# A change to a kernel

A Trainium2 kernel in Tile. Each change is traced through the code before it is run; then its result is given, and at the end why.

## The inputs

From the reference program:

~~~python
D_MODEL = 2048
BATCH = 1
SEQ = 256
DEPTH = 1
DEC_BATCH = 8
DEC_SEQ = 4
PAST_LEN = 2048
PAGE_SIZE = 128
POOL_WINDOWS = (2, 4, 8, 16)
N_POOL_GROUPS = len(POOL_WINDOWS)
POOL_GROUP = D_MODEL // 16
POOL_WIDTH = N_POOL_GROUPS * POOL_GROUP
POOL_BUF = max(POOL_WINDOWS) - 1
CONV_WIDTH = D_MODEL // 2
CONV_K = 3
CONV_BUF = CONV_K - 1
CHUNK = 128
N_SGU_GROUPS = 4
SGU_GROUP = D_MODEL // 16
SGU_WIDTH = N_SGU_GROUPS * SGU_GROUP
N_BRANCH = 3
D_FF = 4 * D_MODEL
N_MOD = 6
EPS = 1e-6
OFF_POOL = 0
OFF_CONV = OFF_POOL + POOL_WIDTH
OFF_SGU = OFF_CONV + 3 * CONV_WIDTH
OFF_GATE = OFF_SGU + 2 * SGU_WIDTH
N_IN = OFF_GATE + N_BRANCH * D_MODEL
kernel_name = "hybrid_pool_conv_sgu_decoder_step"
_drawn_inputs = setup_inputs
def setup_inputs(seed: int = 0) -> dict:
    key = jax.random.key(seed)
    ks = jax.random.split(key, 24)
    f32 = jnp.float32
    nrm = lambda k, shape, s: jax.random.normal(k, shape, f32) * s
    return {
        "x_prompt": nrm(ks[0], (BATCH, SEQ, D_MODEL), 1.0),
        "x_sample": nrm(ks[1], (DEC_BATCH, DEC_SEQ, D_MODEL), 1.0),
        "state_pool": nrm(ks[2], (DEPTH, DEC_BATCH, POOL_BUF, POOL_WIDTH), 1.0),
        "state_conv": nrm(ks[3], (DEPTH, DEC_BATCH, CONV_BUF, CONV_WIDTH), 1.0),
        "c_prompt": nrm(ks[4], (BATCH, D_MODEL), 1.0),
        "c_sample": nrm(ks[5], (DEC_BATCH, D_MODEL), 1.0),
        "norm1": 1.0 + nrm(ks[6], (DEPTH, D_MODEL), 0.05),
        "norm2": 1.0 + nrm(ks[7], (DEPTH, D_MODEL), 0.05),
        "w_ada": nrm(ks[8], (DEPTH, D_MODEL, N_MOD * D_MODEL), 0.5 * D_MODEL ** -0.5),
        "b_ada": nrm(ks[9], (DEPTH, N_MOD * D_MODEL), 0.02),
        "w_in": nrm(ks[10], (DEPTH, D_MODEL, N_IN), D_MODEL ** -0.5),
        "w_pool_grp": nrm(ks[11], (DEPTH, N_POOL_GROUPS, POOL_GROUP, POOL_GROUP), POOL_GROUP ** -0.5),
        "pool_scale": 1.0 + nrm(ks[12], (DEPTH, POOL_WIDTH), 0.1),
        "w_conv": nrm(ks[13], (DEPTH, CONV_K, CONV_WIDTH), CONV_K ** -0.5),
        "sgu_norm": 1.0 + nrm(ks[14], (DEPTH, SGU_WIDTH), 0.05),
        "w_sgu": nrm(ks[15], (DEPTH, N_SGU_GROUPS, CHUNK, CHUNK), CHUNK ** -0.5),
        "b_sgu": 1.0 + nrm(ks[16], (DEPTH, N_SGU_GROUPS, CHUNK), 0.1),
        "w_br_pool": nrm(ks[17], (DEPTH, POOL_WIDTH, D_MODEL), POOL_WIDTH ** -0.5),
        "w_br_conv": nrm(ks[18], (DEPTH, CONV_WIDTH, D_MODEL), CONV_WIDTH ** -0.5),
        "w_br_sgu": nrm(ks[19], (DEPTH, SGU_WIDTH, D_MODEL), SGU_WIDTH ** -0.5),
        "w_out": nrm(ks[20], (DEPTH, D_MODEL, D_MODEL), D_MODEL ** -0.5),
        "w_ff1": nrm(ks[21], (DEPTH, D_MODEL, D_FF), D_MODEL ** -0.5),
        "w_ff2": nrm(ks[22], (DEPTH, D_FF, D_MODEL), D_FF ** -0.5),
        "final_norm": 1.0 + nrm(ks[23], (D_MODEL,), 0.05),
    }
def setup_inputs(seed=0):
    import zlib
    import numpy as np
    out = dict(_drawn_inputs(seed))
    spreads = {}
    factors = {'pool_scale': 3.845, 'b_sgu': 4.886, 'norm2': 3.189}
    for name, (base, spread) in spreads.items():
        noise = np.random.default_rng([zlib.crc32(name.encode()), seed]).standard_normal(out[name].shape)
        drawn = base * np.exp(spread * noise) if base else spread * noise
        out[name] = __import__('jax').numpy.asarray(drawn.astype(out[name].dtype))
    for name, factor in factors.items():
        out[name] = (out[name] * factor).astype(out[name].dtype)
    return out
~~~

## The kernel

This version passes the check below. Parts that the changes do not touch are left out, as marked.

~~~python
from contextlib import ExitStack
import concourse.bass as bass
import concourse.tile as tile
from concourse import mybir
from concourse.masks import make_identity
from concourse._compat import with_exitstack
F32 = mybir.dt.float32
F32R = mybir.dt.float32r
AF = mybir.ActivationFunctionType
ALU = mybir.AluOpType
AX = mybir.AxisListType
P = 128
D = 2048
KT = D // P
TP = 256
NS = 8
TS = 4
T = TP + NS * TS
NSEQ = NS + 1
TU = T + NSEQ + 1
# ... lines 21 to 26 left out
def decoder_step(ctx: ExitStack, tc: tile.TileContext, A: dict, O: dict):
    nc = tc.nc
    V, S, G, PE = nc.vector, nc.scalar, nc.gpsimd, nc.tensor
    const = ctx.enter_context(tc.tile_pool(name="const", bufs=1))
# ... lines 31 to 33 left out
    actp = ctx.enter_context(tc.tile_pool(name="actp", bufs=16))
    gp = ctx.enter_context(tc.tile_pool(name="gp", bufs=11))
    sp = ctx.enter_context(tc.tile_pool(name="sp", bufs=2))
    psA = ctx.enter_context(tc.tile_pool(name="psA", bufs=6, space=bass.MemoryType.PSUM))
    psB = ctx.enter_context(tc.tile_pool(name="psB", bufs=2, space=bass.MemoryType.PSUM))
    def raw(shape=(P, 2, 512)):
        return rawp.tile(list(shape), F32, tag="raw", name="raw")
    def gtile(shape=(P, 4, T)):
        return gp.tile(list(shape), F32, tag="g", name="g")
    def atile(dt=F32R, shape=(P, 4, TU)):
        return actp.tile(list(shape), dt, tag="act", name="act")
    def bankA():
        return psA.tile([P, 512], F32, tag="acc", name="acc")
    def bankB():
        return psB.tile([P, 512], F32, tag="misc", name="misc")
    c72 = gtile((P, 256))[0:72]
    nc.sync.dma_start(out=c72[0:8, :], in_=A["c_prompt"].rearrange("o (i f) -> (o i) f", f=256))
    nc.sync.dma_start(out=c72[8:72, :], in_=A["c_sample"].rearrange("n (i f) -> (n i) f", f=256))
    xs = []
    for tt, (src, rows) in enumerate(((A["x_prompt"][0, 0:128, :], 128), (A["x_prompt"][0, 128:256, :], 128),
                                      (A["x_sample"].rearrange("n t d -> (n t) d"), 32))):
# ... lines 55 to 73 stand in the diff
    V.memset(ones, 1.0)
    th = gtile((P, 256))[0:72]
    S.activation(out=th, in_=c72, func=AF.Tanh, scale=0.5)
    V.scalar_tensor_tensor(out=th, in0=th, scalar=1.0, in1=c72, op0=ALU.add, op1=ALU.mult)
    V.tensor_scalar_mul(th, th, 0.5)
    cT = const.tile([P, KT, 32], F32, name="cT")
    V.memset(cT, 0.0)
    cps = bankB()
    for hf in range(2):
        PE.transpose(out=cps[:, hf * 72:hf * 72 + 72], in_=th[:, hf * P:(hf + 1) * P], identity=ident[:72, :72])
    V.tensor_copy(out=cT.rearrange("p (i h) s -> p h i s", h=2)[:, :, :, 0:NSEQ],
                  in_=cps[:, 0:144].rearrange("p (h s i) -> p h i s", h=2, i=8))
    vT = const.tile([P, P + NB], F32, name="vT")
    def prep_vec():
        vps = bankB()
        PE.transpose(out=vps[:, 0:P], in_=vecA, identity=ident)
        PE.transpose(out=vps[:, P:P + NB], in_=vecB, identity=ident[:NB, :NB])
        V.tensor_copy(out=vT, in_=vps[:, 0:P + NB])
    bT, n1T, n2T = vT[:, 0:96], vT[:, 96:112], vT[:, 112:128]
    psT, wcT, fnT = vT[:, 128:132], vT[:, 132:156], vT[:, 156:172]
    H = [None] * 4
    st = {}
    mod = const.tile([P, 6, KT, NSEQ], F32, name="mod")
    def mod_rows(m, k0, n):
        dst = mod[:, m, k0:k0 + n, :]
        V.tensor_tensor(out=dst, in0=dst, in1=bT[:, m * 16 + k0:m * 16 + k0 + n].unsqueeze(2).broadcast_to([P, n, NSEQ]),
                        op=ALU.add)
# ... lines 101 to 105 left out
    class AdaFirst:
        nraw, early = 2, False
        def __init__(self, st, t0, nt, i):
            self.st, self.t0, self.nt, self.i = st, t0, nt, i
            self.nk = 8 // nt
        def load(self):
            self.w = []
            for m in range(2):
                w = raw((P, self.nk, self.nt * P))
                c0 = m * D + self.t0 * P
                r0 = self.i * self.nk * P
                nc.sync.dma_start(out=w, in_=A["w_ada"][0, r0:r0 + self.nk * P, c0:c0 + self.nt * P]
                                  .rearrange("(t p) n -> p t n", p=P))
                self.w.append(w)
        def split(self):
            pass
        def mm(self):
            if self.i == 0:
                self.st["acc"] = bankB()
            acc = self.st["acc"][:, 0:self.nt * P]
            for i in range(self.nk):
                kt = self.i * self.nk + i
                for m in range(2):
# ... lines 129 to 134 stand in the diff
                return [(1, lambda: self.finish(ev))]
            return []
        def finish(self, ev):
            t0, nt = self.t0, self.nt
            tp = bankB()
            for b in range(nt):
                PE.transpose(out=tp[:, b * P:(b + 1) * P], in_=ev[:, b * P:(b + 1) * P], identity=ident)
            tv = tp[:, 0:nt * P].rearrange("p (b m k s) -> p m b s k", b=nt, m=2, k=2)
            for m in range(2):
                V.tensor_reduce(out=mod[:, m, t0:t0 + nt, :], in_=tv[:, m, :, 0:NSEQ, :], axis=AX.X, op=ALU.add)
                mod_rows(m, t0, nt)
# ... lines 146 to 152 stand in the diff
    class Ada:
        nraw, early = 2, False
        def __init__(self, st, m, kt):
            self.st, self.m, self.kt = st, m, kt
        def load(self):
            self.w = []
            for hf in range(2):
                w = raw((P, 1024))
                c0 = self.m * D + hf * 1024
                nc.sync.dma_start(out=w, in_=A["w_ada"][0, self.kt * P:(self.kt + 1) * P, c0:c0 + 1024])
                self.w.append(w)
        def split(self):
            pass
        def mm(self):
            if self.kt == 0:
                self.st["acc"] = bankB()
            acc = self.st["acc"]
            for j in range(4):
                PE.matmul(out=acc[32 * j:32 * j + 32, :], lhsT=cT[:, self.kt, :],
                          rhs=self.w[j // 2][:, (j % 2) * 512:(j % 2 + 1) * 512],
                          start=self.kt == 0, stop=self.kt == KT - 1)
            if self.kt == KT - 1:
                ev = sp.tile([P, 512], F32, tag="ev", name="ev", bufs=1)
                S.copy(out=ev, in_=acc)
                return [(2, lambda: self.finish(ev))]
            return []
        def finish(self, ev):
            tp = bankB()
            for b in range(4):
                PE.transpose(out=tp[:, b * P:(b + 1) * P], in_=ev[:, b * P:(b + 1) * P], identity=ident)
            m = self.m
            V.tensor_copy(out=mod[:, m, :, :].rearrange("p (q b) s -> p q b s", b=4),
                          in_=tp.rearrange("p (b q s) -> p q b s", b=4, q=4)[:, :, :, 0:NSEQ])
            mod_rows(m, 0, KT)
    class Piece:
        nraw, early = 1, True
        def __init__(self, st, src, k0, n0, kts, rhs, first, last, done, width=T):
            self.st, self.src, self.k0, self.n0, self.width = st, src, k0, n0, width
            self.kts, self.rhs, self.first, self.last, self.done = kts, rhs, first, last, done
        def load(self):
# ... lines 193 to 200 left out
        def mm(self):
# ... lines 202 to 213 left out
            if self.last:
                hooks = self.done([a[:, 0:self.width] for a in self.st["acc"]]) or []
            return hooks
    def group(src, n0, kts, rhs, done, krow0=0, width=T):
        st = {}
        np_ = len(kts) // 2
        return [Piece(st, src, krow0 + i * 256, n0, kts[2 * i:2 * i + 2], rhs, i == 0, i == np_ - 1, done, width)
                for i in range(np_)]
    def chunked(src, n0, rhs, done, chunks):
        part = {}
        last = len(chunks) - 1
        def gather(c):
            def fn(ps):
                if c == 0:
                    part["t"] = atile(F32, (P, 4, T))
                t = part["t"]
                for b in range(4):
                    if c == 0:
                        S.copy(out=t[:, b, :], in_=ps[b])
# ... lines 233 to 248 stand in the diff
            return self.fn() or []
    def drive(items):
        pend = []
        nl = ns = held = 0
        for i, it in enumerate(items):
            while ns < min(len(items), i + LOOK_SPLIT):
                if nl == ns:
                    held += items[nl].nraw
                    items[nl].load()
                    nl += 1
                items[ns].split()
                if items[ns].early:
                    held -= items[ns].nraw
                ns += 1
                while nl < len(items) and held + items[nl].nraw <= RAW:
                    held += items[nl].nraw
                    items[nl].load()
                    nl += 1
            for h in it.mm():
                pend.append([h[0] + 1, h[1]])
# ... lines 269 to 286 left out
    def split_into(hi, lo, src, scale=None):
        if scale is None:
            S.copy(out=hi, in_=src)
            V.tensor_sub(out=lo, in0=src, in1=hi.bitcast(F32))
        else:
            S.mul(out=hi, in_=src, mul=scale)
            V.scalar_tensor_tensor(out=lo, in0=src, scalar=scale, in1=hi.bitcast(F32),
                                   op0=ALU.mult, op1=ALU.subtract)
    def split_act(src, scale=None):
        hi, lo = atile(), atile()
        split_into(hi[:, :, 0:T], lo[:, :, 0:T], src, scale)
        return hi, lo
    def rstd_of(out, ss, n, rows, name):
        v = sp.tile([P, out.shape[1]], F32, tag=name + "v", name=name + "v", bufs=1)
        t = sp.tile([P, out.shape[1]], F32, tag=name + "t", name=name + "t", bufs=1)
        v, t, out = v[:rows], t[:rows], out[:rows]
        V.tensor_scalar(out=v, in0=ss, scalar1=1.0 / n, scalar2=EPS, op0=ALU.mult, op1=ALU.add)
        S.activation(out=t, in_=v, func=AF.Sqrt)
        V.reciprocal(out=out, in_=t)
        V.tensor_mul(out=t, in0=out, in1=out)
        V.tensor_mul(out=t, in0=t, in1=v)
        V.tensor_scalar(out=t, in0=t, scalar1=-0.5, scalar2=1.5, op0=ALU.mult, op1=ALU.add)
        V.tensor_mul(out=out, in0=out, in1=t)
    TILES = ((0, 128), (128, 128), (256, 32))
    def bcast_rstd(rstd, bank):
        ps = bank()
        for t_, (c0, n) in enumerate(TILES):
            dg = sp.tile([P, P], F32, tag="diag", name="diag")
            V.tensor_scalar_mul(dg[:n, :n], ident[:n, :n], rstd[:n, t_:t_ + 1])
            PE.matmul(out=ps[:, c0:c0 + n], lhsT=ones[:n, :], rhs=dg[:n, :n], start=True, stop=True)
# ... lines 317 to 325 stand in the diff
                            scalar2=mod[:, mh, k0 + b, 0:1], op0=ALU.mult, op1=ALU.add)
        ts_ = t[:, :, TP:T].rearrange("p b (n i) -> p b n i", i=TS)
        for m, op in ((ms, ALU.mult), (mh, ALU.add)):
            V.tensor_tensor(out=ts_, in0=ts_,
                            in1=mod[:, m, k0:k0 + n, 1:NSEQ].unsqueeze(3).broadcast_to([P, n, NS, TS]), op=op)
        split_into(dst[0][:, b0:b0 + n, 0:T], dst[1][:, b0:b0 + n, 0:T], t)
    def residual(x, q, b, ps, mg):
        kt = 4 * q + b
        V.scalar_tensor_tensor(out=x[:, b, 0:TP], in0=ps[:, 0:TP], scalar=mod[:, mg, kt, 0:1],
                               in1=x[:, b, 0:TP], op0=ALU.mult, op1=ALU.add)
        t = sp.tile([P, NS * TS], F32, tag="rt", name="rt", bufs=2)
        V.tensor_tensor(out=t.rearrange("p (n i) -> p n i", i=TS), in0=ps[:, TP:T].rearrange("p (n i) -> p n i", i=TS),
                        in1=mod[:, mg, kt, 1:NSEQ].unsqueeze(2).broadcast_to([P, NS, TS]), op=ALU.mult)
        G.tensor_add(out=x[:, b, TP:T], in0=x[:, b, TP:T], in1=t)
    X = [gtile() for _ in range(4)]
    def prep_x():
        ssx = const.tile([P, 3, 2], F32, name="ssx")
        V.memset(ssx, 1.0)
        for tt, (halves, rows) in enumerate(xs):
            for hf in range(2):
                junk = gtile((P, 1024))
                S.activation(out=junk[:rows], in_=halves[hf][:rows], func=AF.Square,
                             accum_out=ssx[:rows, tt, hf:hf + 1])
        for b in range(KT):
            acc = bankA()
            for tt, (halves, rows) in enumerate(xs):
                PE.transpose(out=acc[:, tt * P:tt * P + rows],
                             in_=halves[b // 8][:rows, (b % 8) * P:(b % 8 + 1) * P], identity=ident[:rows, :rows])
            (V.tensor_copy if b % 2 else S.copy)(out=X[b // 4][:, b % 4, :], in_=acc[:, 0:T])
        ss1 = const.tile([P, 3], F32, name="ss1")
        V.tensor_reduce(out=ss1, in_=ssx, axis=AX.X, op=ALU.add)
# ... lines 357 to 367 stand in the diff
    sgT = const.tile([P, 4, P], F32, name="sgT")
    bd = const.tile([32, 4, 32], F32, name="bd")
    rc = const.tile([P, 15], F32, name="rc")
    spT = const.tile([P, 4, 120], F32, name="spT")
# ... lines 372 to 392 stand in the diff
            PE.transpose(out=tp[:, g * P:(g + 1) * P], in_=st["wsg"][:, g, :], identity=ident)
        V.tensor_copy(out=sgT.rearrange("p g i -> p (g i)"), in_=tp)
        for n in range(NS):
            G.dma_start(out=bd[4 * n:4 * n + 4, :, 4 * n:4 * n + 4], in_=sgT[0:4, :, 0:4])
    def prep_states():
        stp, stc = st["stp"], st["stc"]
        tp = bankB()
        for g in range(4):
            PE.transpose(out=tp[:, g * 120:(g + 1) * 120], in_=stp[0:120, g * P:(g + 1) * P], identity=ident[:120, :120])
        V.tensor_copy(out=spT.rearrange("p g r -> p (g r)"), in_=tp[:, 0:480])
        tp = bankB()
        for b in range(8):
            PE.transpose(out=tp[:, b * 16:(b + 1) * 16], in_=stc[0:16, b * P:(b + 1) * P], identity=ident[:16, :16])
        V.tensor_copy(out=scT.rearrange("p g r -> p (g r)"), in_=tp[:, 0:128])
    rhs_h = rhs_of(H)
# ... lines 408 to 417 stand in the diff
        V.tensor_mul(out=t, in0=t, in1=v)
# ... lines 419 to 426 stand in the diff
        V.memset(ss, 1.0)
        rv = const.tile([P, 3], F32, name="rv")
        st["vt"] = [gtile((P, 512)), gtile((P, 512)), gtile((P, 512))]
        junk = gtile((P, 512))
        for tt, (c0, n) in enumerate(TILES):
            tp = bankB()
            for b in range(4):
                PE.transpose(out=tp[:n, b * P:(b + 1) * P], in_=st["gv"][:, b, c0:c0 + n], identity=ident)
# ... lines 435 to 439 left out
        for tt, (c0, n) in enumerate(TILES):
            vt = st["vt"][tt]
            V.scalar_tensor_tensor(out=vt[:n], in0=vt[:n], scalar=rv[:n, tt:tt + 1], in1=sgn[:n],
                                   op0=ALU.mult, op1=ALU.mult)
        G.dma_start(out=O["new_v_prompt"][0, 0], in_=st["vt"][1])
        G.dma_start(out=O["new_v_sample"][0].rearrange("n t f -> (n t) f"), in_=st["vt"][2][0:32])
        return [(3, spatial)]
    def spatial():
        sg = gtile()
        st["sg"] = sg
        vt = st["vt"]
        for g in range(4):
            gs = slice(g * P, (g + 1) * P)
            ps = bankB()
            for k in range(2):
                PE.matmul(out=ps[:, k * P:(k + 1) * P], lhsT=vt[k][:, gs], rhs=sgT[:, g, :], start=True, stop=True)
            PE.matmul(out=ps[:, TP:T], lhsT=vt[2][0:32, gs], rhs=bd[:, g, :], start=True, stop=True)
            V.tensor_tensor(out=sg[:, g, 0:TP].rearrange("p (k i) -> p k i", k=2),
                            in0=ps[:, 0:TP].rearrange("p (k i) -> p k i", k=2),
                            in1=bsg[:, g, :].unsqueeze(1).broadcast_to([P, 2, P]), op=ALU.add)
# ... lines 460 to 472 stand in the diff
            for i in range(2):
                g = 2 * h + i
                S.copy(out=f[:, i, 15:15 + TP], in_=ps[g][:, 0:TP])
                fsam = f[:, i, 15 + TP:WP].rearrange("p (n k) -> p n k", k=19)
# ... lines 477 to 496 stand in the diff
            V.tensor_mul(out=m[:, 0:w - 1], in0=cur[:, 15:15 + w - 1], in1=rc[:, 0:w - 1])
            V.tensor_sub(out=d[:, g, 0:w - 1], in0=m[:, 0:w - 1], in1=f[:, 15:15 + w - 1])
            sv = cur[:, 15 + TP:WP].rearrange("p (n k) -> p n k", k=19)[:, :, 15:19]
# ... lines 500 to 509 stand in the diff
            ps = bankB()
            PE.matmul(out=ps[:, 0:T], lhsT=wgp[:, g, :], rhs=st["pd"][:, g, :], start=True, stop=True)
            V.tensor_scalar_mul(y[:, g, :], ps[:, 0:T], psT[:, g:g + 1])
        BR[0] = split_act(y)
        tp = bankB()
        for g in range(4):
            PE.transpose(out=tp[0:47, g * P:(g + 1) * P], in_=st["ptail"][:, g, :], identity=ident)
        o = gtile((P, 512))
        S.copy(out=o[0:47], in_=tp[0:47])
        G.dma_start(out=O["new_pool_prompt"][0, 0], in_=o[0:15])
# ... lines 520 to 532 stand in the diff
            for b in range(4):
                G.tensor_copy(out=zs[:, b, :, 0:2], in_=scT[:, 4 * h + b, :].rearrange("p (n k) -> p n k", k=2))
                V.tensor_mul(out=z[:, b, 2:2 + TP], in0=ps[b][:, 0:TP], in1=st["xc"][:, b, 0:TP])
                V.tensor_mul(out=zs[:, b, :, 2:6], in0=ps[b][:, TP:T].rearrange("p (n i) -> p n i", i=TS),
                             in1=st["xc"][:, b, TP:T].rearrange("p (n i) -> p n i", i=TS))
            cv = gtile((P, 4, WC))
            L = WC - 2
            for b in range(4):
                wk = [wcT[:, k * 8 + 4 * h + b:k * 8 + 4 * h + b + 1] for k in range(3)]
                S.mul(out=cv[:, b, 0:L], in_=z[:, b, 0:L], mul=wk[0])
                V.scalar_tensor_tensor(out=cv[:, b, 0:L], in0=z[:, b, 1:1 + L], scalar=wk[1], in1=cv[:, b, 0:L],
                                       op0=ALU.mult, op1=ALU.add)
# ... lines 545 to 551 stand in the diff
            return [(4, lambda: conv_tail(h, zt))]
        return done
    def conv_tail(h, zt):
        tp = bankB()
        for b in range(4):
            PE.transpose(out=tp[0:18, b * P:(b + 1) * P], in_=zt[:, b, :], identity=ident)
        o = gtile((P, 512))
        S.copy(out=o[0:18], in_=tp[0:18])
        hs = slice(h * 512, (h + 1) * 512)
# ... lines 561 to 567 stand in the diff
            for b in range(4):
                V.tensor_mul(out=y[:, b, 0:TP], in0=ps[b][:, 0:TP], in1=cv[:, b, 0:TP])
                V.tensor_mul(out=y[:, b, TP:T].rearrange("p (n i) -> p n i", i=TS),
                             in0=ps[b][:, TP:T].rearrange("p (n i) -> p n i", i=TS), in1=cs[:, b, :, 2:6])
            BR[1 + h] = split_act(y)
        return done
    M = [None] * 4
    MH = [None] * 4
    def done_gate(ps):
        t = gtile()
# ... lines 578 to 580 left out
    def done_br(j, b3):
        def done(ps):
            t = st["gate"]
            if b3 == 0:
                M[j] = gtile()
            for b in range(4):
                dst = M[j] if b3 == 0 else t
                V.scalar_tensor_tensor(out=dst[:, b, :], in0=t[:, b, :], scalar=1.0, in1=ps[b],
                                       op0=ALU.add, op1=ALU.mult)
            if b3:
                G.tensor_add(out=M[j], in0=M[j], in1=t)
        return done
    def split_merged(q):
        MH[q] = split_act(M[q], 0.5)
    sq_acc = const.tile([P, T], F32, name="sq_acc")
    def add_squares(q):
        sq = gtile()
        S.activation(out=sq, in_=X[q], func=AF.Square)
        G.tensor_add(out=sq[:, 0:2, :], in0=sq[:, 0:2, :], in1=sq[:, 2:4, :])
        if q == 0:
            G.tensor_add(out=sq_acc, in0=sq[:, 0, :], in1=sq[:, 1, :])
        else:
            G.tensor_add(out=sq[:, 0, :], in0=sq[:, 0, :], in1=sq[:, 1, :])
            G.tensor_add(out=sq_acc, in0=sq_acc, in1=sq[:, 0, :])
    def done_out(q):
# ... lines 606 to 611 stand in the diff
        ps = bankB()
        ss = const.tile([P, 3], F32, name=name)
        V.memset(ss, 1.0)
        for t_, (c0, n) in enumerate(TILES):
            PE.matmul(out=ps[:n, t_:t_ + 1], lhsT=sq_acc[:, c0:c0 + n], rhs=ones[:, 0:1], start=True, stop=True)
        V.tensor_copy(out=ss[:, 0:2], in_=ps[:, 0:2])
        V.tensor_copy(out=ss[0:32, 2:3], in_=ps[0:32, 2:3])
        r = const.tile([P, 3], F32, name=name + "r")
# ... lines 620 to 633 stand in the diff
            for b in range(4):
                S.activation(out=r[:, b, :], in_=ps[b], func=AF.Relu)
# ... lines 636 to 641 stand in the diff
            for b in range(4):
                residual(X[j], j, b, ps[b], 5)
            if q4 < 3:
                return
            add_squares(j)
            xf = gtile()
            for b in range(4):
                S.mul(out=xf[:, b, :], in_=X[j][:, b, :], mul=fnT[:, 4 * j + b:4 * j + b + 1])
            def out_t():
                for t_, (c0, n) in enumerate(TILES):
                    tp = bankB()
                    for b in range(4):
                        PE.transpose(out=tp[:n, b * P:(b + 1) * P], in_=xf[:, b, c0:c0 + n], identity=ident)
                    if j % 2 == 0:
                        Y[t_][j // 2] = atile(F32, (P, 1024))
                    (V.tensor_copy if t_ % 2 else S.copy)(out=Y[t_][j // 2][:n, (j % 2) * 512:(j % 2 + 1) * 512],
                                                          in_=tp[:n])
            return [(3 if j < 3 else 0, out_t)]
        return done
    def finish():
        r = sum_squares("n3")
        outs = (O["y_prompt"][0, 0:128, :], O["y_prompt"][0, 128:256, :],
                O["y_sample"].rearrange("n t d -> (n t) d"))
        for t_, (c0, n) in enumerate(TILES):
            for hf in range(2):
                y = Y[t_][hf]
                if hf:
                    S.mul(out=y[:n], in_=y[:n], mul=r[:n, t_:t_ + 1])
                else:
                    V.tensor_scalar_mul(y[:n], y[:n], r[:n, t_:t_ + 1])
                nc.sync.dma_start(out=outs[t_][:, hf * 1024:(hf + 1) * 1024], in_=y[:n])
    def interleave(main, extra, tail):
        out, n, done = [], len(main) - tail, 0
        for i, x in enumerate(main):
            while done < len(extra) and done * n <= i * len(extra):
                out.append(extra[done])
                done += 1
            out.append(x)
        return out + extra[done:]
    chunks = [(0, 2), (2, 2), (4, 4), (8, 4), (12, 4)]
    first = [(OFF_V, done_v), (OFF_XC, done_xc), (OFF_CC, done_cc(0)), (OFF_BC, done_bc(0)), (OFF_U, done_u),
# ... lines 683 to 695 stand in the diff
    main = []
    main += group(w_in, OFF_BC + 512, K16, rhs_h, done_bc(1))
    brw = (A["w_br_pool"][0], A["w_br_conv"][0], A["w_br_sgu"][0])
    brk = ([0, 1, 2, 3], list(range(4, 12)), list(range(12, 16)))
    rhs_br = rhs_of(BR)
    for j in range(4):
        for b3 in range(3):
            main += group(w_in, OFF_G + b3 * D + j * 512, K16, rhs_h, done_gate)
            if j == 3 and b3 == 2:
                main.append(Call(lambda: [split_merged(q) for q in range(3)] and None))
            main += group(brw[b3], j * 512, brk[b3], rhs_br, done_br(j, b3))
    main.append(Call(lambda: split_merged(3)))
# ... lines 708 to 725 stand in the diff
        "b_ada", "w_in", "w_pool_grp", "pool_scale", "w_conv", "sgu_norm", "w_sgu", "b_sgu", "w_br_pool",
        "w_br_conv", "w_br_sgu", "w_out", "w_ff1", "w_ff2", "final_norm"]
_OUTS = [("y_prompt", (1, 256, 2048)), ("y_sample", (8, 4, 2048)), ("new_pool_prompt", (1, 1, 15, 512)),
         ("new_conv_prompt", (1, 1, 2, 1024)), ("new_v_prompt", (1, 1, 128, 512)),
         ("new_pool_sample", (1, 8, 15, 512)), ("new_conv_sample", (1, 8, 2, 1024)),
         ("new_v_sample", (1, 8, 4, 512))]
# ... lines 732 to 749 left out
~~~

## The check

Each version is built for the chip and then run in the instruction-level simulator with its race detector on. The run must end, and the outputs must be finite and agree with the reference within bounds. A version can fail by a data race, a semaphore race, a deadlock, NaN or inf, wrong values, a read of memory that it has not written, or a refusal by the build. The simulator fills memory that was never written with NaN and refuses most reads of bytes that still belong to an earlier tile. Tile gives a tile its slot at its first write; tiles of one tag take their slots in the order in which the code first writes them, while other ready work may be reordered; a deadlock over slots is found when the kernel is built.

## Change 1, to the kernel above

~~~diff
--- before.py
+++ after.py
@@ -55,19 +55,19 @@
         halves = []
         for hf in range(2):
             t_ = atile(F32, (P, 1024))
-            S.dma_start(out=t_[:rows], in_=src[:, hf * 1024:(hf + 1) * 1024])
+            nc.sync.dma_start(out=t_[:rows], in_=src[:, hf * 1024:(hf + 1) * 1024])
             halves.append(t_)
         xs.append((halves, rows))
     vecs = gtile((P, 2, P))
     vecA = vecs[:, 0, :]
-    S.dma_start(out=vecA[0:96], in_=A["b_ada"].rearrange("o (r f) -> (o r) f", f=P))
-    S.dma_start(out=vecA[96:112], in_=A["norm1"].rearrange("o (r f) -> (o r) f", f=P))
-    S.dma_start(out=vecA[112:128], in_=A["norm2"].rearrange("o (r f) -> (o r) f", f=P))
+    G.dma_start(out=vecA[0:96], in_=A["b_ada"].rearrange("o (r f) -> (o r) f", f=P))
+    G.dma_start(out=vecA[96:112], in_=A["norm1"].rearrange("o (r f) -> (o r) f", f=P))
+    G.dma_start(out=vecA[112:128], in_=A["norm2"].rearrange("o (r f) -> (o r) f", f=P))
     NB = 44
     vecB = vecs[0:NB, 1, :]
-    S.dma_start(out=vecB[0:4], in_=A["pool_scale"].rearrange("o (r f) -> (o r) f", f=P))
-    S.dma_start(out=vecB[4:28], in_=A["w_conv"].rearrange("o k (r f) -> (o k r) f", f=P))
-    S.dma_start(out=vecB[28:44], in_=A["final_norm"].rearrange("(r f) -> r f", f=P))
+    G.dma_start(out=vecB[0:4], in_=A["pool_scale"].rearrange("o (r f) -> (o r) f", f=P))
+    G.dma_start(out=vecB[4:28], in_=A["w_conv"].rearrange("o k (r f) -> (o k r) f", f=P))
+    G.dma_start(out=vecB[28:44], in_=A["final_norm"].rearrange("(r f) -> r f", f=P))
     ident = const.tile([P, P], F32, name="ident")
     make_identity(nc, ident)
     ones = const.tile([P, P], F32, name="ones")
@@ -129,6 +129,8 @@
                     j = 2 * m + i % 2
                     PE.matmul(out=acc[32 * j:32 * j + 32, :], lhsT=cT[:, kt, :], rhs=self.w[m][:, i, :],
                               start=kt < 2, stop=kt >= KT - 2)
+            if self.i == 2 * self.nt - 2:
+                self.st["xn"] = normed(X[self.t0 // 4], st["bc1"], self.t0 % 4, self.nt)
             if (self.i + 1) * self.nk == KT:
                 ev = sp.tile([P, 512], F32, tag="ev", name="ev", bufs=1)
                 S.copy(out=ev[:, 0:self.nt * P], in_=acc)
@@ -146,7 +148,7 @@
             q, b0 = t0 // 4, t0 % 4
             if H[q] is None:
                 H[q] = (atile(), atile())
-            modulated(H[q], X[q], st["bc1"], q, 1, 0, b0, nt)
+            modulated(H[q], self.st["xn"], q, 1, 0, b0, nt)
     def ada_first(t0, nt):
         s_ = {}
         return [AdaFirst(s_, t0, nt, i) for i in range(2 * nt)]
@@ -233,16 +235,17 @@
                     else:
                         V.tensor_add(out=t[:, b, :], in0=ps[b], in1=t[:, b, :])
                 if c == last:
-                    return done([t[:, b, :] for b in range(4)])
+                    return done([t[:, b, :] for b in range(4)], t)
             return fn
         return [group(src, n0, list(range(t0, t0 + nt)), rhs, gather(c), krow0=t0 * P)
                 for c, (t0, nt) in enumerate(chunks)]
     class Call:
         nraw, early = 0, False
-        def __init__(self, fn):
-            self.fn = fn
+        def __init__(self, fn, load=None):
+            self.fn, self.ld = fn, load
         def load(self):
-            pass
+            if self.ld:
+                self.ld()
         def split(self):
             pass
         def mm(self):
@@ -317,9 +320,11 @@
         bc = sp.tile([P, T], F32, tag="rbc", name="rbc", bufs=1)
         S.copy(out=bc, in_=ps[:, 0:T])
         return bc
-    def modulated(dst, x, bc, q, ms, mh, b0=0, n=4):
+    def normed(x, bc, b0=0, n=4):
         t = gtile()[:, 0:n, :]
         V.tensor_mul(out=t, in0=x[:, b0:b0 + n, :], in1=bc.unsqueeze(1).broadcast_to([P, n, T]))
+        return t
+    def modulated(dst, t, q, ms, mh, b0=0, n=4):
         k0 = 4 * q + b0
         for b in range(n):
             V.tensor_scalar(out=t[:, b, 0:TP], in0=t[:, b, 0:TP], scalar1=mod[:, ms, k0 + b, 0:1],
@@ -357,11 +362,11 @@
         r1 = const.tile([P, 3], F32, name="r1")
         rstd_of(r1, ss1, D, P, "n1")
         st["bc1"] = bcast_rstd(r1, bankA)
-    def rhs_of(hl):
-        def f(kt):
-            hi, lo = hl[kt // 4]
-            return hi[:, kt % 4, 0:T], lo[:, kt % 4, 0:T]
-        return f
+    def rhs_of(parts, width=T):
+        def rhs(kt):
+            hi, lo = parts[kt // 4]
+            return hi[:, kt % 4, 0:width], lo[:, kt % 4, 0:width]
+        return rhs
     wgp = const.tile([P, 4, P], F32, name="wgp")
     sgn = const.tile([P, 512], F32, name="sgn")
     bsg = const.tile([P, 4, P], F32, name="bsg")
@@ -372,21 +377,23 @@
     scT = const.tile([P, 8, 16], F32, name="scT")
     def load_consts():
         wsg = st["wsg"] = gtile((P, 4, P))
-        S.dma_start(out=wsg, in_=A["w_sgu"][0].rearrange("g i j -> i g j"))
+        nc.sync.dma_start(out=wsg, in_=A["w_sgu"][0].rearrange("g i j -> i g j"))
         st["stp"] = gtile((P, 512))
-        S.dma_start(out=st["stp"][0:120], in_=A["state_pool"][0].rearrange("n k f -> (n k) f"))
+        nc.sync.dma_start(out=st["stp"][0:120], in_=A["state_pool"][0].rearrange("n k f -> (n k) f"))
         st["stc"] = gtile((P, 1024))
-        S.dma_start(out=st["stc"][0:16], in_=A["state_conv"][0].rearrange("n k f -> (n k) f"))
-        S.dma_start(out=sgn, in_=A["sgu_norm"].broadcast_to([P, 512]))
-        S.dma_start(out=wgp, in_=A["w_pool_grp"][0].rearrange("g c d -> c g d"))
-        S.dma_start(out=bsg.rearrange("p g i -> p (g i)"),
+        nc.sync.dma_start(out=st["stc"][0:16], in_=A["state_conv"][0].rearrange("n k f -> (n k) f"))
+        nc.sync.dma_start(out=sgn, in_=A["sgu_norm"].broadcast_to([P, 512]))
+        nc.sync.dma_start(out=wgp, in_=A["w_pool_grp"][0].rearrange("g c d -> c g d"))
+        nc.sync.dma_start(out=bsg.rearrange("p g i -> p (g i)"),
                     in_=A["b_sgu"].rearrange("o g i -> o (g i)").broadcast_to([P, 512]))
+    def mask_consts():
+        wsg = st["wsg"]
         G.affine_select(out=wsg, in_=wsg, compare_op=ALU.is_ge, fill=0.0, base=0, pattern=[[0, 4], [-1, P]],
                         channel_multiplier=1)
         G.memset(bd, 0.0)
         for t_ in range(15):
             G.memset(rc[:, t_:t_ + 1], 1.0 / (t_ + 1))
-        G.dma_start(out=O["new_pool_sample"][0, :, 0:11, :], in_=A["state_pool"][0, :, 4:15, :])
+        nc.sync.dma_start(out=O["new_pool_sample"][0, :, 0:11, :], in_=A["state_pool"][0, :, 4:15, :])
     def prep_sgu():
         tp = bankB()
         for g in range(4):
@@ -408,10 +415,7 @@
     w_in = A["w_in"][0]
     K16 = list(range(KT))
     BR = [None] * 4
-    def gelu2(ps):
-        v = gtile()
-        for b in range(4):
-            S.copy(out=v[:, b, :], in_=ps[b])
+    def gelu2(v):
         t = gtile()
         S.activation(out=t, in_=v, func=AF.Square)
         V.tensor_scalar(out=t, in0=t, scalar1=0.044715, scalar2=1.0, op0=ALU.mult, op1=ALU.add)
@@ -419,8 +423,8 @@
         S.activation(out=t, in_=t, func=AF.Tanh, scale=SQRT_2_PI)
         V.scalar_tensor_tensor(out=v, in0=t, scalar=1.0, in1=v, op0=ALU.add, op1=ALU.mult)
         return v
-    def done_v(ps):
-        st["gv"] = gelu2(ps)
+    def done_v(ps, t):
+        st["gv"] = gelu2(t)
         return [(4, v_norm)]
     def v_norm():
         ss = const.tile([P, 3], F32, name="ssv")
@@ -460,13 +464,13 @@
             V.tensor_tensor(out=sg[:, g, TP:T].rearrange("p (n i) -> p n i", i=TS),
                             in0=ps[:, TP:T].rearrange("p (n i) -> p n i", i=TS),
                             in1=bsg[:, g, 0:TS].unsqueeze(1).broadcast_to([P, NS, TS]), op=ALU.add)
-    def done_u(ps):
-        gu = gelu2(ps)
+    def done_u(ps, t):
+        gu = gelu2(t)
         V.scalar_tensor_tensor(out=gu, in0=gu, scalar=0.5, in1=st["sg"], op0=ALU.mult, op1=ALU.mult)
         BR[3] = split_act(gu)
     WP = 15 + TP + NS * 19
-    def done_p(ps):
-        fs = []
+    def done_p(ps, _):
+        fs, ws = [], []
         for h in range(2):
             f = gtile((P, 2, WP))
             V.memset(f[:, :, 0:15], 0.0)
@@ -477,20 +481,32 @@
                 S.copy(out=fsam[:, :, 15:19], in_=ps[g][:, TP:T].rearrange("p (n i) -> p n i", i=TS))
                 G.tensor_copy(out=fsam[:, :, 0:15], in_=spT[:, g, :].rearrange("p (n k) -> p n k", k=15))
             fs.append(f)
-        d = gtile()
-        st["pd"] = d
         tail = gtile((P, 4, 47))
         for g in range(4):
             f = fs[g // 2][:, g % 2, :]
-            w = 2 << g
-            lad = gtile((P, 2, WP))
+            G.tensor_copy(out=tail[:, g, 0:15], in_=f[:, TP:TP + 15])
+            G.tensor_copy(out=tail[:, g, 15:47].rearrange("p (n i) -> p n i", i=TS),
+                          in_=f[:, 15 + TP:WP].rearrange("p (n k) -> p n k", k=19)[:, :, 15:19])
+        lad = gtile((P, 2, WP))
+        for g in range(4):
+            f = fs[g // 2][:, g % 2, :]
+            if g % 2 == 0:
+                ws.append(gtile((P, 2, WP)))
             cur, off = f, 0
             for s in range(g + 1):
                 sh = 1 << s
-                nxt = lad[:, s % 2, :]
+                nxt = ws[g // 2][:, g % 2, :] if s == g else lad[:, s % 2, :]
                 off += sh
                 G.tensor_add(out=nxt[:, off:WP], in0=cur[:, off:WP], in1=cur[:, off - sh:WP - sh])
                 cur = nxt
+        st["ptail"], st["pf"], st["pw"] = tail, fs, ws
+        return [(6, pool_diff)]
+    def pool_diff():
+        d = gtile()
+        st["pd"] = d
+        for g in range(4):
+            f, cur = st["pf"][g // 2][:, g % 2, :], st["pw"][g // 2][:, g % 2, :]
+            w = 2 << g
             V.scalar_tensor_tensor(out=d[:, g, 0:TP], in0=cur[:, 15:15 + TP], scalar=1.0 / w, in1=f[:, 15:15 + TP],
                                    op0=ALU.mult, op1=ALU.subtract)
             m = sp.tile([P, 15], F32, tag="edge", name="edge")
@@ -500,10 +516,7 @@
             fv = f[:, 15 + TP:WP].rearrange("p (n k) -> p n k", k=19)[:, :, 15:19]
             V.scalar_tensor_tensor(out=d[:, g, TP:T].rearrange("p (n i) -> p n i", i=TS), in0=sv, scalar=1.0 / w,
                                    in1=fv, op0=ALU.mult, op1=ALU.subtract)
-            G.tensor_copy(out=tail[:, g, 0:15], in_=f[:, TP:TP + 15])
-            G.tensor_copy(out=tail[:, g, 15:47].rearrange("p (n i) -> p n i", i=TS), in_=fv)
-        st["ptail"] = tail
-        return [(5, pool_mm)]
+        return [(2, pool_mm)]
     def pool_mm():
         y = gtile()
         for g in range(4):
@@ -520,13 +533,10 @@
         for n in range(NS):
             G.dma_start(out=O["new_pool_sample"][0, n, 11:15, :], in_=o[15 + 4 * n:19 + 4 * n])
     WC = 2 + TP + NS * 6
-    def done_xc(ps):
-        xc = gtile()
-        for b in range(4):
-            S.copy(out=xc[:, b, :], in_=ps[b])
-        st["xc"] = xc
+    def done_xc(ps, t):
+        st["xc"] = t
     def done_cc(h):
-        def done(ps):
+        def done(ps, _):
             z = gtile((P, 4, WC))
             zs = z[:, :, 2 + TP:WC].rearrange("p b (n k) -> p b n k", k=6)
             V.memset(z[:, :, 0:2], 0.0)
@@ -545,7 +555,7 @@
                 V.scalar_tensor_tensor(out=cv[:, b, 0:L], in0=z[:, b, 2:2 + L], scalar=wk[2], in1=cv[:, b, 0:L],
                                        op0=ALU.mult, op1=ALU.add)
             st["cv", h] = cv
-            zt = sp.tile([P, 4, 18], F32, tag="zt", name="zt")
+            zt = sp.tile([P, 4, 18], F32, tag="zt", name="zt", bufs=1)
             G.tensor_copy(out=zt[:, :, 0:2], in_=z[:, :, TP:TP + 2])
             for b in range(4):
                 G.tensor_copy(out=zt[:, b, 2:18].rearrange("p (n k) -> p n k", k=2), in_=zs[:, b, :, 4:6])
@@ -561,7 +571,7 @@
         G.dma_start(out=O["new_conv_prompt"][0, 0, :, hs], in_=o[0:2])
         G.dma_start(out=O["new_conv_sample"][0, :, :, hs].rearrange("n k f -> (n k) f"), in_=o[2:18])
     def done_bc(h):
-        def done(ps):
+        def done(ps, _=None):
             cv = st["cv", h]
             cs = cv[:, :, TP:WC - 2 + 0].rearrange("p b (n k) -> p b n k", k=6)
             y = gtile()
@@ -606,6 +616,7 @@
         def done(ps):
             for b in range(4):
                 residual(X[q], q, b, ps[b], 2)
+            scaled(q)
             add_squares(q)
         return done
     def sum_squares(name):
@@ -620,14 +631,29 @@
         rstd_of(r, ss, D, P, name)
         return r
     H2 = [None] * 4
+    U = [None] * 4
+    def scaled(q):
+        t = gtile((P, 4, TU))
+        for b in range(4):
+            V.tensor_scalar_mul(t[:, b, 0:TP], X[q][:, b, 0:TP], mod[:, 4, 4 * q + b, 0:1])
+        V.tensor_tensor(out=t[:, :, TP:T].rearrange("p b (n i) -> p b n i", i=TS),
+                        in0=X[q][:, :, TP:T].rearrange("p b (n i) -> p b n i", i=TS),
+                        in1=mod[:, 4, 4 * q:4 * q + 4, 1:NSEQ].unsqueeze(3).broadcast_to([P, 4, NS, TS]), op=ALU.mult)
+        G.tensor_copy(out=t[:, :, T:T + NSEQ], in_=mod[:, 3, 4 * q:4 * q + 4, :])
+        G.memset(t[:, :, T + NSEQ:TU], 0.0)
+        U[q] = (atile(), atile())
+        split_into(U[q][0], U[q][1], t)
     def norm2_a():
         st["r2"] = sum_squares("n2")
     def norm2_b():
-        bc = bcast_rstd(st["r2"], bankB)
-        for q in range(4):
+        st["bc2"] = bcast_rstd(st["r2"], bankB)
+    def norm2_c(q):
+        def fn():
             H2[q] = (atile(), atile())
-            modulated(H2[q], X[q], bc, q, 4, 3)
+            modulated(H2[q], normed(X[q], st["bc2"]), q, 4, 3)
+        return fn
     F = [None] * 4
+    R = [None] * 2
     def done_ff1(i):
         def done(ps):
             r = gtile()
@@ -636,6 +662,24 @@
             V.tensor_mul(out=r, in0=r, in1=r)
             F[i] = split_act(r)
         return done
+    def done_ff1_scaled(i):
+        def done(ps):
+            r = gtile()
+            sh = sp.tile([P, 4, NSEQ], F32, tag="shc", name="shc", bufs=1)
+            for b in range(4):
+                V.tensor_mul(out=r[:, b, :], in0=ps[b][:, 0:T], in1=st["bc2"])
+                V.tensor_copy(out=sh[:, b, :], in_=ps[b][:, T:T + NSEQ])
+            rs = r[:, :, TP:T].rearrange("p b (n i) -> p b n i", i=TS)
+            V.tensor_tensor(out=rs, in0=rs, in1=sh[:, :, 1:NSEQ].unsqueeze(3).broadcast_to([P, 4, NS, TS]), op=ALU.add)
+            for b in range(4):
+                S.activation(out=r[:, b, 0:TP], in_=r[:, b, 0:TP], func=AF.Relu, bias=sh[:, b, 0:1])
+            S.activation(out=r[:, :, TP:T], in_=r[:, :, TP:T], func=AF.Relu)
+            V.tensor_mul(out=r, in0=r, in1=r)
+            R[i] = r
+        return done
+    def split_scaled():
+        for i in range(2):
+            F[i] = split_act(R[i])
     Y = [[None] * 2 for _ in range(3)]
     def done_ff2(q4, j):
         def done(ps):
@@ -683,13 +727,17 @@
              (OFF_P, done_p), (OFF_XC + 512, done_xc), (OFF_CC + 512, done_cc(1))]
     first = [chunked(w_in, n0, rhs_h, dn, chunks) for n0, dn in first]
     a0 = ada_first(*chunks[0])
-    items = a0[0:2] + [Call(prep_vec), Call(prep_x)] + a0[2:]
+    fill = []
+    for m in (2, 3, 4, 5):
+        s_ = {}
+        fill += [Ada(s_, m, kt) for kt in range(KT)]
+    items = [Call(prep_x)] + a0[0:2] + [Call(prep_vec)] + a0[2:]
     for c in range(len(chunks)):
         ps_ = [x for g_ in first for x in g_[c]]
-        ex = ada_first(*chunks[c + 1]) if c + 1 < len(chunks) else []
+        ex = ada_first(*chunks[c + 1]) if c + 1 < len(chunks) else fill[0:8]
         mix = interleave(ps_, ex, 2)
         if c == 0:
-            mix = mix[:4] + [Call(load_consts)] + mix[4:]
+            mix = mix[:4] + [Call(mask_consts, load_consts)] + mix[4:]
         if c == 1:
             mix = mix[:4] + [Call(prep_states)] + mix[4:8] + [Call(prep_sgu)] + mix[8:]
         items += mix
@@ -708,18 +756,24 @@
     rhs_m = rhs_of(MH)
     for q in range(4):
         main += group(A["w_out"][0], q * 512, K16, rhs_m, done_out(q))
-    fill = []
-    for m in (2, 3, 4, 5):
-        s_ = {}
-        fill += [Ada(s_, m, kt) for kt in range(KT)]
-    items += interleave(main, fill, 6)
-    items += [Call(norm2_a), Call(norm2_b)]
-    rhs_h2, rhs_f = rhs_of(H2), rhs_of(F)
+    items += interleave(main, fill[8:48], 10)
+    rhs_u, rhs_h2, rhs_f = rhs_of(U, TU), rhs_of(H2), rhs_of(F)
+    w1, w2 = A["w_ff1"][0], A["w_ff2"][0]
+    g0 = group(w1, 0, K16, rhs_u, done_ff1_scaled(0), width=TU)
+    g1 = group(w1, 512, K16, rhs_u, done_ff1_scaled(1), width=TU)
+    g2 = group(w1, 1024, K16, rhs_h2, done_ff1(2))
+    g3 = group(w1, 1536, K16, rhs_h2, done_ff1(3))
+    mlp = g0[0:3] + [Call(norm2_a)] + g0[3:5] + [Call(norm2_b)] + g0[5:]
+    for q in range(4):
+        mlp += [g1[2 * q], Call(norm2_c(q)), g1[2 * q + 1]]
+    mlp += g2[0:1] + [Call(split_scaled)] + g2[1:] + g3
+    items += interleave(mlp, fill[48:], 2)
     for q4 in range(4):
-        for i in range(4):
-            items += group(A["w_ff1"][0], q4 * D + i * 512, K16, rhs_h2, done_ff1(i))
+        if q4:
+            for i in range(4):
+                items += group(w1, q4 * D + i * 512, K16, rhs_h2, done_ff1(i))
         for j in range(4):
-            items += group(A["w_ff2"][0], j * 512, K16, rhs_f, done_ff2(q4, j), krow0=q4 * D)
+            items += group(w2, j * 512, K16, rhs_f, done_ff2(q4, j), krow0=q4 * D)
     drive(items)
     finish()
 _INS = ["x_prompt", "x_sample", "state_pool", "state_conv", "c_prompt", "c_sample", "norm1", "norm2", "w_ada",
~~~

### Trace

1. Hunks in order. (a) x, b_ada, norm and vector loads move to `nc.sync` and `G` queues. (b) AdaFirst calls `normed` at item 2*nt-2, storing a gtile in `xn`. (c) `finish` passes `xn` to `modulated`. (d) `gather` passes its act tile on; `Call` gains `load`. (e) `modulated` is split into `normed` and `modulated`. (f) `rhs_of` gains a width. (g) `load_consts` is split from `mask_consts`. (h) `gelu2`, `done_v`, `done_u` and `done_xc` use the act tile in place. (i) `done_p` is split with `pool_diff`; new `ws` gtiles. (j) `zt` gets bufs=1. (k) `done_out` calls `scaled(q)`, reading `mod` rows 4 and 3 and filling `U`. (l) norm2 splits in three. (m) `done_ff1_scaled`, `split_scaled`, `R`, tag "shc". (n) items are reordered: `prep_x` first, `fill[0:8]` beside the last chunk, `fill[8:48]` in `main` with tail 10, `fill[48:]` in `mlp`.

2. Early order. Does `prep_x` need anything from `prep_vec`? It reads `xs`, `ident` and `ones`, and writes `X`, `r1` and `bc1`. None is from `vT`. For chunk (0,2), nt=2 and items are i=0..3; `self.i == 2 * self.nt - 2` is i=2, in `a0[2:]`, after `Call(prep_x)`. For nt=4 it is i=6 of 0..7. `bT` is read in `finish`, after `Call(prep_vec)`. The names exist before their reads.

3. `load_consts` as a load hook. `drive` calls `items[nl].load()` before that item's `split` and `mm`, so `st["wsg"]` exists for `mask_consts`. At worst the three gtiles come before the `prep_x` tiles: 3 + vecs 1 + X 4 + junk 1 = 9 of 11 slots. That fits.

4. Act slots in the last chunk. H holds 8 and the eight part tiles hold 8, which is 16 of 16. `done_bc(0)` needs two for BR[1]: the XC and CC tiles have had their last reads in `done_cc(0)`. `done_u` needs two for BR[3]: the BC tile, read by `y`, and the V tile, read by `v_norm` four items after V. `pool_mm` needs two: the U and P tiles. BR[2] takes the XC+512 and CC+512 tiles. The total ends at 8 + 8 = 16 with every release earlier in code.

5. Gtile slots around `done_p`. X 4, fs 2, tail 1, lad 1 and ws 2 make 10. After lad goes, 9 stay. After P come main pieces 12 to 15 and one extra (e=7 at i=13, since e*14 <= 8i), so CC+512 is done five items on, ahead of the hook of 6. `z` and `cv` then bring 9 to 11, just the limit. `pool_diff` then writes `d`; `z` is last read by the copies to `zt` and by `cv`, none of which wait on `d`, so the slot comes back. No cycle appears.

6. PSUM tag "misc", two slots. Ada keeps one for its accumulation; `v_norm`, `spatial` and `pool_mm` take the other one at a time and evacuate it. The Ada of the next m takes its bank after `S.copy(out=ev, in_=acc)` has been coded. `zt` with one slot: `conv_tail(0)` runs four items after CC(0), well before CC+512. These close.

7. Who writes `mod[:, 4, ...]` before `scaled(q)` reads it? The sole writer of row 4 is `Ada.finish` with m=4, hooked by `return [(2, lambda: self.finish(ev))]` when `self.kt == KT - 1`. `fill` is m=2 at 0..15, m=3 at 16..31, m=4 at 32..47 and m=5 at 48..63. So m=4, kt=15 is `fill[47]`, which is element e=39 of `fill[8:48]`.

8. Length of `main`. The first group has 8 pieces. Each j has three gate groups of 8 and branch groups of 2, 4 and 2 pieces: 32 per j, 128 in all. With 8 that is 136; the Call at j=3 makes 137, the Call of `split_merged(3)` 138. Then w_out q=0 is pieces 138 to 145, q=1 is 146 to 153, q=2 is 154 to 161, q=3 is 162 to 169. `len(main)` is 170.

9. Placement in `interleave(main, fill[8:48], 10)`. n = 160, and `done * n <= i * len(extra)` is done*160 <= i*40, so element e goes before `main[4e]`. First trips: e=0 before main[0], e=1 before main[4]. Middle: e=24 (m=4, kt=0) before main[96]. Last: e=39 before main[156]. The `finish` of m=4 follows at least that item.

10. The reader. The last piece of w_out q=0 is main[145]; its `mm` runs `self.done(...)` at once, not as a hook. That calls `residual` four times and then `scaled(0)`, whose first instruction is `V.tensor_scalar_mul(t[:, b, 0:TP], X[q][:, b, 0:TP], mod[:, 4, 4 * q + b, 0:1])`. At main[145], m=4 has been placed only through e=36 (4*36 = 144), so its accumulation is still open in PSUM. Nothing has written `mod[:, 4, 0:4, :]`. `scaled(1)` at main[153] has the same fault; q=2 at main[161] and q=3 at main[169] come after `finish`.

11. Could Tile order the read after the write? Dependencies follow code order: the read is emitted first, so the later `tensor_copy` in `finish` is the one that waits. No memset of `mod` appears in the printed lines, and `mod` is a const tile whose rows 0 to 3 are already written, so its slot exists and the build has no cause to stop. Could row 4 be covered by another write? AdaFirst writes only m 0 and 1, and Ada m 2 and 3 write their own rows. The read therefore meets unwritten bytes.

12. Row 3, read by `G.tensor_copy(out=t[:, :, T:T + NSEQ], in_=mod[:, 3, ...])`, is m=3, e=8..23, before main[92]. Row 2 is earlier. Those are written in time.

13. Remaining places. `U` (8 act) with MH (8) is 16; H2 takes MH's slots after w_out; F takes U's slots, and `split_scaled` stands after `g2[0:1]`, behind all of `g1`. `bc2` is set by `norm2_b` after `g0[4]`, before `g0[7]` ends. `fill[48:]` ends two pieces before `mlp` ends, and m=5 is first read in `done_ff2`, at least eight pieces later. `GpSimd` copies touch only SBUF here. These hold.

14. Weighing. The one fault found is certain on every schedule: `scaled(0)` and `scaled(1)` read `mod` row 4 eleven and three main pieces before its last Ada product is even issued. The simulator's fill is NaN; NaN (E) is the nearest alternative label. The earliest event is the read of memory never written, so the forecast is that read.

Verdict before the run: it reads memory that it has not written, or goes out of bounds (chance of passing: 3 in 100).

### Result

The version read memory that it had not written, or went out of bounds.

~~~text
RuntimeError: Attempt to read data for sbuf tensor mod_122 (id: 19) accessed memory that's uninitialized
~~~

## Trying a fix

Step 10 found this fault: `scaled(0)` at main[145] reads row 4 of `mod`, the message's `mod_122`, before that row's `finish`. Row 4 must be finished before the first `done_out`; reserving more tail covers `scaled(1)` too and keeps `scaled` in place.

~~~diff
--- before.py
+++ after.py
@@ -757,5 +757,5 @@
     for q in range(4):
         main += group(A["w_out"][0], q * 512, K16, rhs_m, done_out(q))
-    items += interleave(main, fill[8:48], 10)
+    items += interleave(main, fill[8:48], 30)
     rhs_u, rhs_h2, rhs_f = rhs_of(U, TU), rhs_of(H2), rhs_of(F)
     w1, w2 = A["w_ff1"][0], A["w_ff2"][0]
~~~

With n = 140, element 39 goes before `main[137]`, and its two-item `finish` should run by about `main[139]`, ahead of `scaled(0)` at `main[145]`. Rows 2 and 3 also end earlier. Extras come every 3.5 pieces instead of 4, with the same two misc banks and one `ev`, so slot trouble is unlikely. The remaining risk is a later fault in the feed-forward part, which the first run may not have reached. Chance of passing: 87 in 100.

The patched version passed the check.

The patch cures the fault: the product of m=4 is issued eight places ahead of `scaled(0)`, and the run's pass agrees; it was not run on a chip. The forecast's `main[139]` for `finish` rests on left-out lines of `drive`, and the run shows only that it came in time. No feed-forward fault showed. The patch gives up Ada items beside `main[137]` to `main[156]`. No other printed place needs mending.

## Why change 1 failed

Tile orders a read and a write of the same bytes of a tile in the order in which the code writes them, so a later writer cannot serve an earlier reader. In the kernel before change 1, row 4 was first read outside `finish` in `norm2_b`, after all of `fill`; that order protected it. On a chip the faulty version would scale by whatever bytes lay in that row (not run).

The trace in hindsight. The forecast of the trace was right. Steps 7 to 10 decided it, and their recounts hold.

False: step 13, "`fill[48:]` ends two pieces before `mlp` ends". `mlp` has 39 items, n is 37, and the last of 16 elements goes before mlp[35], leaving four; the conclusion stands.

The message names `mod` but not the row; together with the pass after only Ada items were moved, it bears out step 11, that no other write covers row 4. When the hook runs rests on left-out lines of `drive`, but in the failing version the product itself is issued too late whatever they say. A deadlock over slots is found at the build, and the failing version got past the build into the simulator; so neither version has such a deadlock, as steps 3 to 6 say. That does not show that each of their slot counts is exact.

To carry over. When a change moves a read into an earlier callback of an interleaved item list, compute the index where the last item of its producer is placed, plus its hook delay, and compare it with the index of the first reader.
